# A change to a kernel

A Trainium2 kernel in Tile. Each change is traced through the code before it is run; then its result is given, and at the end why.

## The inputs

From the reference program:

~~~python
D_MODEL = 1024
BATCH = 1
SEQ = 256
DEPTH = 2
GRID_W = 64
CTX_LEN = 256
MLSTM_HEADS = 4
MLSTM_HEAD_DIM = D_MODEL // MLSTM_HEADS
D_MLSTM = MLSTM_HEADS * MLSTM_HEAD_DIM
MLSTM_CHUNK = 64
QK_CONV = 5
N_GATES = 2 * 2 * MLSTM_HEADS
FOURIER_GROUPS = 4
D_FOURIER = D_MODEL
FOURIER_GROUP_DIM = D_FOURIER // FOURIER_GROUPS
D_CONV = D_MODEL
DW_KERNEL = 31
D_FF = 2816
N_BRANCH = 3
D_BRANCH = D_MODEL
ALPHA = (2 * DEPTH) ** 0.25
BETA = (8 * DEPTH) ** -0.25
LN_EPS = 1e-5
IN_SIZES = (D_MLSTM, D_MLSTM, D_MLSTM, N_GATES, D_MLSTM, D_FOURIER, D_CONV, D_CONV, N_BRANCH * D_MODEL)
N_IN = sum(IN_SIZES)
N_QKVG = 3 * D_MLSTM + N_GATES
kernel_name = "hybrid_mlstm_fnet_conformer_prefix_dit"
_drawn_inputs = setup_inputs
def setup_inputs(seed: int = 0) -> dict:
    key = jax.random.key(seed)
    ks = jax.random.split(key, 24)
    nrm = lambda k, s: jax.random.normal(k, s, dtype=jnp.float32)
    i_bias = 0.1 * nrm(ks[10], (DEPTH, 2, 1, MLSTM_HEADS))
    f_bias = jnp.linspace(3.0, 6.0, MLSTM_HEADS, dtype=jnp.float32) + 0.1 * nrm(ks[11], (DEPTH, 2, 1, MLSTM_HEADS))
    return {
        "x": nrm(ks[0], (BATCH, SEQ, D_MODEL)),
        "c": nrm(ks[1], (BATCH, D_MODEL)),
        "ctx": nrm(ks[2], (BATCH, CTX_LEN, D_MODEL)),
        "c_ctx": nrm(ks[3], (D_MODEL,)),
        "w_ada": nrm(ks[4], (DEPTH, D_MODEL, 9 * D_MODEL)) * (0.5 * D_MODEL ** -0.5),
        "b_ada": 0.02 * nrm(ks[5], (DEPTH, 9 * D_MODEL)),
        "ln_g": 1.0 + 0.02 * nrm(ks[6], (DEPTH, 3, D_MODEL)),
        "ln_b": 0.02 * nrm(ks[7], (DEPTH, 3, D_MODEL)),
        "ffn_w1": nrm(ks[8], (DEPTH, 2, D_MODEL, D_FF)) * D_MODEL ** -0.5,
        "ffn_w3": nrm(ks[9], (DEPTH, 2, D_MODEL, D_FF)) * D_MODEL ** -0.5,
        "ffn_w2": nrm(ks[12], (DEPTH, 2, D_FF, D_MODEL)) * (D_FF ** -0.5 * BETA),
        "w_in": nrm(ks[13], (DEPTH, D_MODEL, N_IN)) * D_MODEL ** -0.5,
        "b_gates": jnp.concatenate([i_bias, f_bias], axis=2).reshape(DEPTH, N_GATES),
        "qk_conv_w": nrm(ks[14], (DEPTH, QK_CONV, 2 * D_MLSTM)) * QK_CONV ** -0.5,
        "mh_norm_g": 1.0 + 0.02 * nrm(ks[15], (DEPTH, D_MLSTM)),
        "dw_w": nrm(ks[16], (DEPTH, DW_KERNEL, D_CONV)) * DW_KERNEL ** -0.5,
        "dw_b": 0.02 * nrm(ks[17], (DEPTH, D_CONV)),
        "conv_norm_g": 1.0 + 0.02 * nrm(ks[18], (DEPTH, D_CONV)),
        "conv_norm_b": 0.02 * nrm(ks[19], (DEPTH, D_CONV)),
        "w_branch": nrm(ks[20], (DEPTH, N_BRANCH, D_BRANCH, D_MODEL)) * D_BRANCH ** -0.5,
        "w_out": nrm(ks[21], (DEPTH, D_MODEL, D_MODEL)) * (D_MODEL ** -0.5 * BETA),
    }
def setup_inputs(seed=0):
    import zlib
    import numpy as np
    out = dict(_drawn_inputs(seed))
    spreads = {}
    factors = {'ctx': 2.706,
     'c_ctx': 3.442,
     'b_ada': 5.534,
     'mh_norm_g': 49.999,
     'dw_b': 8.0,
     'conv_norm_g': 38.649,
     'conv_norm_b': 36.773}
    for name, (base, spread) in spreads.items():
        noise = np.random.default_rng([zlib.crc32(name.encode()), seed]).standard_normal(out[name].shape)
        drawn = base * np.exp(spread * noise) if base else spread * noise
        out[name] = jnp.asarray(drawn.astype(out[name].dtype))
    for name, factor in factors.items():
        out[name] = (out[name] * factor).astype(out[name].dtype)
    return out
~~~

## The kernel

This version passes the check below.

~~~python
import math
from contextlib import ExitStack
import numpy as np
import concourse.bass as bass
from concourse import mybir
F32 = mybir.dt.float32
F32R = mybir.dt.float32r
AF = mybir.ActivationFunctionType
ALU = mybir.AluOpType
PSUM = bass.MemoryType.PSUM
L = 2
P = 128
D = 1024
KT = 8
TX = 256
NH = 4
DH = 256
FF = 2816
FT = 22
GROUPS = [range(0, 6), range(6, 14), range(14, 22)]
QKC = 5
DWC = 31
ALPHA = (2 * L) ** 0.25
EPS = 1e-5
GRID_W = 64
C_ADA = 0
C_LNG = 72
C_LNB = 96
C_QK = 120
C_MH = 200
C_DW = 208
C_DWB = 456
C_CNG = 464
C_CNB = 472
C_BG = 480
NPC = 481
T_Q, T_K, T_O, T_F, T_CV, T_CG, T_MG = 0, 8, 16, 24, 32, 40, 48
NST = 72
XR = slice(0, TX)
CR = slice(TX, 2 * TX)
def hybrid_kernel(tc, x, ctx, pos, cc, wada, pcol, w1, w3, w2a, w2b, wst, wv, wg, wbr, wout, dft, idn, out):
    nc = tc.nc
    es = ExitStack()
    cst = es.enter_context(tc.tile_pool(name="cst", bufs=1))
    wp = es.enter_context(tc.tile_pool(name="wp", bufs=5))
    sp = es.enter_context(tc.tile_pool(name="sp", bufs=NSLOT))
    sm = es.enter_context(tc.tile_pool(name="sm", bufs=4))
    mmp = es.enter_context(tc.tile_pool(name="mmp", bufs=4, space=PSUM))
    atp = es.enter_context(tc.tile_pool(name="atp", bufs=4, space=PSUM))
    drp = es.enter_context(tc.tile_pool(name="drp", bufs=1, space=bass.MemoryType.DRAM))
    cnt = [0]
    def nm(s):
        cnt[0] += 1
        return f"{s}_{cnt[0]}"
    def slot(name, w=512, dt=F32):
        return sp.tile([P, 516], dt, tag="S", name=nm(name))[:, :w]
    def small(name, w):
        return sm.tile([P, w], F32, tag=f"{name}", name=nm(name))
    def bank(pool, name):
        return pool.tile([P, 512], F32, tag="ps", name=nm(name))
    act = nc.scalar.activation
    V = nc.vector
    PE = nc.tensor
    ident = cst.tile([P, P], F32, name="ident")
    nc.sync.dma_start(out=ident, in_=idn)
    sc = cst.tile([P, KT, 32], F32, name="sc")
    cct = cst.tile([P, KT, 2], F32, name="cct")
    nc.sync.dma_start(out=cct, in_=cc)
    pc = cst.tile([P, L, NPC], F32, name="pc")
    nc.sync.dma_start(out=pc, in_=pcol)
    onem = cst.tile([P, P], F32, name="onem")
    nc.gpsimd.memset(onem, 1.0 / D)
    ones = cst.tile([P, TX], F32, name="ones")
    nc.gpsimd.memset(ones, 1.0)
    mhalf = cst.tile([P, 8], F32, name="mhalf")
    nc.gpsimd.memset(mhalf, -0.5)
    nc.gpsimd.memset(sc, 0.0)
    act(sc[:, :, 0:2], cct, AF.Silu)
    RT = cst.tile([P, 512], F32, name="RT")
    RM = cst.tile([P, 512], F32, name="RM")
    me = cst.tile([P, 2], F32, name="me")
    nc.gpsimd.memset(RT, 0.0)
    nc.gpsimd.memset(RM, 0.0)
    nc.gpsimd.memset(me, 0.0)
    dfh = cst.tile([P, 2, 512], F32R, name="dfh")
    dfl = cst.tile([P, 2, 512], F32R, name="dfl")
    ada = [cst.tile([P, 9, 2, KT], F32, name=f"ada{l}") for l in range(L)]
    mod = [cst.tile([P, 3, 2, 2, KT], F32, name=f"mod{l}") for l in range(L)]
    lng = cst.tile([P, L, 2, 24], F32, name="lng")
    qkw = cst.tile([P, L, 80], F32, name="qkw")
    dww = cst.tile([P, L, 256], F32, name="dww")
    mhg = cst.tile([P, L, KT], F32, name="mhg")
    def col(l, c):
        return pc[:, l, c:c + 1]
    def prep_params():
        for l in range(L):
            V.tensor_scalar(lng[:, l, 0, :], pc[:, l, C_LNG:C_LNG + 24], ALPHA, None, op0=ALU.mult)
            V.tensor_scalar(lng[:, l, 1, :], pc[:, l, C_LNB:C_LNB + 24], ALPHA, None, op0=ALU.mult)
            V.tensor_copy(qkw[:, l, 0:40], pc[:, l, C_QK:C_QK + 40])
            V.tensor_scalar(qkw[:, l, 40:80], pc[:, l, C_QK + 40:C_QK + 80], DH ** -0.5, None, op0=ALU.mult)
            V.tensor_scalar(dww[:, l, 0:248], pc[:, l, C_DW:C_DW + 248], 0.5, None, op0=ALU.mult)
            V.tensor_scalar(mhg[:, l, :], pc[:, l, C_MH:C_MH + 8], 0.5, None, op0=ALU.mult)
    def prep_dft():
        for k in range(2):
            t = slot("dftr")
            nc.sync.dma_start(out=t, in_=dft[:, k, :])
            act(dfh[:, k, :], t, AF.Copy)
            V.tensor_tensor(dfl[:, k, :], t, dfh[:, k, :].bitcast(F32), op=ALU.subtract)
    queue = []
    busy = [False]
    def bg(n):
        if busy[0]:
            return
        busy[0] = True
        while n > 0 and queue:
            try:
                next(queue[0])
                n -= 1
            except StopIteration:
                queue.pop(0)
        busy[0] = False
    def flush():
        while queue:
            bg(1)
    rate = [0.0]
    debt = [0.0]
    def tick():
        debt[0] += rate[0]
        n = int(debt[0])
        debt[0] -= n
        bg(n)
    def wchunk(src, w=1024):
        tick()
        with tc.high_priority(offset=PRE):
            raw = wp.tile([P, 1024], F32, tag="raw", name=nm("raw"))[:, :w]
            nc.sync.dma_start(out=raw, in_=src)
            hi = wp.tile([P, 1024], F32R, tag="hi", name=nm("whi"))[:, :w]
            lo = wp.tile([P, 1024], F32R, tag="lo", name=nm("wlo"))[:, :w]
            act(hi, raw, AF.Copy)
            V.tensor_tensor(lo, raw, hi.bitcast(F32), op=ALU.subtract)
        return hi, lo
    def split_into(h, l, src):
        act(h, src, AF.Copy)
        V.tensor_tensor(l, src, h.bitcast(F32), op=ALU.subtract)
    def mm3(ps, W, X, ks, cs, first=True, last=True):
        n = len(ks)
        for i, kt in enumerate(ks):
            wh = W[0][:, i * P:(i + 1) * P]
            wl = W[1][:, i * P:(i + 1) * P]
            xh, xl = X[kt][0][:, cs], X[kt][1][:, cs]
            PE.matmul(ps, wh, xh, start=first and i == 0, stop=False)
            PE.matmul(ps, wh, xl, start=False, stop=False)
            PE.matmul(ps, wl, xh, start=False, stop=last and i == n - 1)
    def proj(tiles, X, nk, T, halves):
        parts = [XR, CR] if halves and T == 512 else [slice(0, T)]
        for r in parts:
            for ps, W, *x_only in tiles:
                if r == XR or not any(x_only):
                    mm3(ps[:, r], W, X, range(nk), r)
    def streams(T):
        return [(0, XR)] if T == TX else [(0, XR), (1, CR)]
    def ada_job(l, v):
        ps = bank(atp, "adaps")
        for kt in range(KT):
            raw = wp.tile([P, 1024], F32, tag="raw", name=nm("araw"))
            nc.sync.dma_start(out=raw, in_=wada[l, kt * P:(kt + 1) * P, v * D:(v + 1) * D])
            for j in range(4):
                PE.matmul(ps[32 * j:32 * j + 32, 0:256], sc[:, kt, :], raw[:, 256 * j:256 * j + 256],
                          start=kt == 0, stop=kt == KT - 1)
            yield
        rows = slot("adar", 256)
        act(rows, ps[:, 0:256], AF.Copy)
        pt = bank(atp, "adat")
        for hf in range(2):
            PE.transpose(pt[:, hf * P:(hf + 1) * P], rows[:, hf * P:(hf + 1) * P], ident)
        view = pt[:, 0:256].rearrange("p (hf j q) -> p j hf q", hf=2, j=4)
        for s in range(2):
            V.tensor_tensor(ada[l][:, v, s, :].rearrange("p (j hf) -> p j hf", hf=2), view[:, :, :, s],
                            pc[:, l, C_ADA + 8 * v:C_ADA + 8 * v + 8].rearrange("p (j hf) -> p j hf", hf=2),
                            op=ALU.add)
        sub, kind = divmod(v, 3)
        if kind == 2 and sub != 1:
            V.tensor_scalar(ada[l][:, v, :, :], ada[l][:, v, :, :], 0.5, None, op0=ALU.mult)
        if kind == 1:
            for s in range(2):
                sh, scl = ada[l][:, v - 1, s, :], ada[l][:, v, s, :]
                A, B = mod[l][:, sub, 0, s, :], mod[l][:, sub, 1, s, :]
                if l == 0 and sub == 0:
                    V.tensor_scalar(A, scl, 1.0, None, op0=ALU.add)
                    V.tensor_copy(B, sh)
                    continue
                pl, ps_ = (l, sub - 1) if sub else (l - 1, 2)
                g = pc[:, pl, C_LNG + 8 * ps_:C_LNG + 8 * ps_ + 8]
                b = pc[:, pl, C_LNB + 8 * ps_:C_LNB + 8 * ps_ + 8]
                V.scalar_tensor_tensor(A, scl, 1.0, g, op0=ALU.add, op1=ALU.mult)
                V.scalar_tensor_tensor(B, scl, 1.0, b, op0=ALU.add, op1=ALU.mult)
                V.tensor_tensor(B, B, sh, op=ALU.add)
        yield
    def modcol(l, sub, which, s, dt):
        return mod[l][:, sub, which, s, dt:dt + 1]
    def gatecol(l, sub, s, dt):
        return ada[l][:, 3 * sub + 2, s, dt:dt + 1]
    class Norm:
        def __init__(self):
            self.acc = {}
        def add(self, s, y):
            if s not in self.acc:
                a = self.acc[s] = slot("acc")
                act(a[:, 256:512], y, AF.Square)
                V.tensor_copy(a[:, 0:256], y)
                return
            a = self.acc[s]
            q = slot("sq", 256)
            act(q, y, AF.Square)
            V.tensor_tensor(a[:, 0:256], a[:, 0:256], y, op=ALU.add)
            V.tensor_tensor(a[:, 256:512], a[:, 256:512], q, op=ALU.add)
        def stats(self, s):
            ps = bank(atp, "lnps")
            PE.matmul(ps, onem, self.acc[s], start=True, stop=True)
            tr = slot("lnT")
            V.transpose(tr, ps)
            v = tr.rearrange("p (b j) -> p b j", j=32)
            red = small("lnred", 16)
            V.tensor_tensor(red[:, 0:8], v[:, 0:8, 0], v[:, 0:8, 0], op=ALU.mult)
            V.scalar_tensor_tensor(red[:, 8:16], v[:, 8:16, 0], EPS, red[:, 0:8], op0=ALU.add, op1=ALU.subtract)
            rr = small("lnrr", 16)
            nc.gpsimd.tensor_tensor(rr[:, 0:8], red[:, 8:16], mhalf, op=ALU.pow)
            V.scalar_tensor_tensor(rr[:, 8:16], v[:, 0:8, 0], -1.0, rr[:, 0:8], op0=ALU.mult, op1=ALU.mult)
            bc = slot("lnbc")
            V.transpose(bc.rearrange("p (b j) -> p b j", j=32), rr.unsqueeze(2).to_broadcast([P, 16, 32]))
            return bc
    def norm_tile(bc, y):
        V.tensor_tensor(y, y, bc[:, 0:256], op=ALU.mult)
        V.tensor_tensor(y, y, bc[:, 256:512], op=ALU.add)
    def new_operand(T):
        return [(slot("opH", T, F32R), slot("opL", T, F32R)) for _ in range(KT)]
    def modulate(src, U, dt, l, sub, s, r):
        u = slot("u", 256)
        act(u, src, AF.Identity, scale=modcol(l, sub, 0, s, dt), bias=modcol(l, sub, 1, s, dt))
        split_into(U[dt][0][:, r], U[dt][1][:, r], u)
    def ln_close(N, s, r, ys, l, j, nxt, U):
        with tc.high_priority(offset=HP):
            bc = N.stats(s)
        for dt in range(KT):
            y = ys[dt][:, r]
            norm_tile(bc, y)
            modulate(y, U, dt, nxt[0], nxt[1], s, r)
    later = []
    def rescale(ys, l, j, T):
        for dt in range(KT):
            y = ys[dt][:, 0:T]
            act(y, y, AF.Identity, scale=lng[:, l, 0, 8 * j + dt:8 * j + dt + 1],
                bias=lng[:, l, 1, 8 * j + dt:8 * j + dt + 1])
    def run_later():
        while later:
            later.pop(0)()
    def ln_output(N, ys, l, j):
        bc = N.stats(0)
        hs = []
        for dt in range(KT):
            y = ys[dt][:, XR]
            norm_tile(bc, y)
            act(y, y, AF.Identity, scale=col(l, C_LNG + 8 * j + dt), bias=col(l, C_LNB + 8 * j + dt))
            if dt % 4 == 3:
                for tt in range(2):
                    ps = bank(atp, "outps")
                    for i in range(4):
                        PE.transpose(ps[:, i * P:(i + 1) * P], ys[dt - 3 + i][:, tt * P:(tt + 1) * P], ident)
                    o = slot("outs")
                    act(o, ps, AF.Copy)
                    nc.sync.dma_start(out=out[tt * P:(tt + 1) * P, (dt - 3) * P:(dt + 1) * P], in_=o)
    def residual(ps, ys, dt, l, sub, s, r, psr):
        V.scalar_tensor_tensor(ys[dt][:, r], ps[:, psr], gatecol(l, sub, s, dt), ys[dt][:, r],
                               op0=ALU.mult, op1=ALU.add)
    def closing(srcs, ys, l, sub, T, get_chunk, X, ks, nxt, post):
        N = Norm()
        tail = TAIL if T == 512 else 0
        U = None
        for dt in range(KT - tail):
            ps = bank(mmp, "clo")
            mm3(ps[:, 0:T], get_chunk(dt), X, ks, slice(0, T))
            for s, r in streams(T):
                residual(ps, ys, dt, l, sub, s, r, r)
                N.add(s, ys[dt][:, r])
        if tail:
            W = {dt: get_chunk(dt) for dt in range(KT - tail, KT)}
            for s, r in streams(T):
                for dt in range(KT - tail, KT):
                    ps = bank(mmp, "clo")
                    mm3(ps[:, 0:256], W[dt], X, ks, r)
                    residual(ps, ys, dt, l, sub, s, r, slice(0, 256))
                    N.add(s, ys[dt][:, r])
        if nxt is None:
            ln_output(N, ys, l, sub)
            return None
        U = new_operand(T)
        for s, r in streams(T):
            ln_close(N, s, r, ys, l, sub, nxt, U)
        later.append(lambda: rescale(ys, l, sub, T))
        return U
    def ffn(l, i, X, ys, T, nxt):
        sub = 2 * i
        G = {}
        def gated(fts, halves=False):
            tiles = []
            for ft in fts:
                for w in (w1, w3):
                    tiles.append((bank(mmp, "ffps"), wchunk(w[l, i, ft])))
            proj(tiles, X, KT, T, halves)
            for n, ft in enumerate(fts):
                p1, p3 = tiles[2 * n][0], tiles[2 * n + 1][0]
                sg = slot("sg", T)
                act(sg, p1[:, 0:T], AF.Silu)
                V.tensor_tensor(sg, p3[:, 0:T], sg, op=ALU.mult)
                G[ft] = (slot("gh", T, F32R), slot("gl", T, F32R))
                split_into(G[ft][0], G[ft][1], sg)
        gated([0, 1], True)
        run_later()
        for ft in range(2, 7):
            gated([ft])
        for gi, grp in enumerate(GROUPS):
            def chunk(dt):
                if gi == 0:
                    return wchunk(w2a[l, i, dt], 768)
                return wchunk(w2b[l, i, gi - 1, dt])
            if gi == 2:
                U = closing(None, ys, l, sub, T, chunk, G, list(grp), nxt, None)
                break
            for dt in range(KT):
                ps = bank(mmp, "w2ps")
                mm3(ps[:, 0:T], chunk(dt), G, list(grp), slice(0, T))
                for s, r in streams(T):
                    residual(ps, ys, dt, l, sub, s, r, r)
            for ft in grp:
                del G[ft]
            for ft in range(grp[-1] + 2, min(grp[-1] + 10, FT)):
                gated([ft])
        return U
    def conv_taps(dst, src, wcols, n, T):
        dv = dst.rearrange("p (s t) -> p s t", t=TX)
        sv = src.rearrange("p (s t) -> p s t", t=TX)
        for j in range(n):
            o = j - n // 2
            if o == 0:
                continue
            a, b = max(0, -o), TX - max(0, o)
            V.scalar_tensor_tensor(dv[:, :, a:b], sv[:, :, a + o:b + o], wcols[:, j:j + 1], dv[:, :, a:b],
                                   op0=ALU.mult, op1=ALU.add)
            yield
    def mixer(l, X, ys, nxt):
        TQ = 512 if l == 0 else TX
        last = l == L - 1
        hs = drp.tile([KT, P, TQ], F32, name=f"hs{l}")
        cs = drp.tile([KT, P, TQ], F32, name=f"cs{l}")
        pg = bank(mmp, "gps")
        first = [(pg, wchunk(wg[l]))]
        early = {}
        for t in (T_K, T_K + 1, T_Q):
            early[t] = bank(mmp, "qk")
            first.append((early[t], wchunk(wst[l, t]), t == T_Q and last))
        proj(first, X, KT, 512, True)
        run_later()
        for dt in range(KT):
            nc.sync.dma_start(out=hs[dt], in_=ys[dt][:, 0:TQ])
        gs = slot("gs")
        act(gs, pg, AF.Identity, bias=col(l, C_BG))
        lf = slot("lf")
        mn = slot("mn")
        act(lf, gs, AF.Abs)
        act(lf, lf, AF.Exp, scale=-1.0)
        act(lf, lf, AF.Ln, bias=ones[:, 0:1])
        V.tensor_scalar(mn, gs, 0.0, None, op0=ALU.min)
        V.tensor_tensor(lf, mn, lf, op=ALU.subtract)
        RF = slot("RF")
        for s, r in ((1, CR), (0, XR)):
            for d in range(2):
                q = 64 * d
                def rev(ap):
                    return ap[:, ::-1] if d else ap
                V.tensor_tensor_scan(rev(RF[q:q + 4, r]), ones[q + 32:q + 36, :], rev(lf[q + 32:q + 36, r]), 0.0,
                                     op0=ALU.mult, op1=ALU.add)
                V.tensor_tensor(RT[q:q + 4, r], gs[q:q + 4, r], RF[q:q + 4, r], op=ALU.subtract)
                V.tensor_tensor_scan(rev(RM[q:q + 4, r]), rev(RT[q:q + 4, r]), rev(RT[q:q + 4, r]),
                                     0.0 if s else me[q:q + 4, 0:1], op0=ALU.max, op1=ALU.max)
                V.tensor_tensor(RT[q + 32:q + 36, r], RF[q:q + 4, r], RM[q:q + 4, r], op=ALU.add)
                if s:
                    e = r.start if d else r.stop - 1
                    V.tensor_tensor(me[q:q + 4, 0:1], RF[q:q + 4, e:e + 1], RM[q:q + 4, e:e + 1], op=ALU.add)
                    V.tensor_copy(me[q:q + 4, 1:2], RM[q:q + 4, e:e + 1])
        pt = bank(atp, "gt")
        for tt in range(4):
            PE.transpose(pt[:, tt * P:(tt + 1) * P], RT[:, tt * P:(tt + 1) * P], ident)
        pv = pt.rearrange("p (t d q) -> p t d q", t=4, d=2)
        acol = small("acol", 32).rearrange("p (t d h) -> p t d h", t=4, d=2)
        enm = small("enm", 32).rearrange("p (t d h) -> p t d h", t=4, d=2)
        V.tensor_copy(acol, pv[:, :, :, 0:4])
        act(enm, pv[:, :, :, 32:36], AF.Exp, scale=-1.0)
        E = small("E", 16)
        idv = ident.rearrange("p (d q) -> p d q", d=2)[:, :, 0:4]
        for n in range(2):
            V.tensor_scalar(E[:, 8 * n:8 * n + 8].rearrange("p (d h) -> p d h", d=2), idv, me[:, 1 - n:2 - n], None,
                            op0=ALU.mult)
        pe = bank(atp, "pe")
        PE.matmul(pe[:, 0:16], ones[:, 0:P], E, start=True, stop=True)
        mend = small("mend", 16)
        V.tensor_copy(mend, pe[:, 0:16])
        tokw = small("tokw", 16).rearrange("p (t d h) -> p t d h", t=2, d=2)
        mb = mend[:, 0:8].rearrange("p (d h) -> p d h", d=2)
        for t in range(2):
            V.tensor_tensor(tokw[:, t], acol[:, 2 + t], mb, op=ALU.subtract)
        act(tokw, tokw, AF.Exp)
        NC = Norm()
        def conv_job(dt):
            pcv = bank(mmp, "cv")
            proj([(pcv, wchunk(wst[l, T_CV + dt]))], X, KT, TQ, False)
            yield
            pcg = bank(mmp, "cg")
            proj([(pcg, wchunk(wst[l, T_CG + dt]))], X, KT, TQ, False)
            yield
            z = slot("cz", TQ)
            act(z, pcg[:, 0:TQ], AF.Tanh, scale=0.5)
            V.scalar_tensor_tensor(z, z, 1.0, pcv[:, 0:TQ], op0=ALU.add, op1=ALU.mult)
            y = slot("cy", TQ)
            wc = dww[:, l, 31 * dt:31 * dt + 31]
            act(y, z, AF.Identity, scale=wc[:, 15:16], bias=col(l, C_DWB + dt))
            for n, _ in enumerate(conv_taps(y, z, wc, DWC, TQ)):
                if n % 2:
                    yield
            for s, r in streams(TQ):
                NC.add(s, y[:, r])
            nc.sync.dma_start(out=cs[dt], in_=y)
            yield
        for dt in range(KT):
            queue.append(conv_job(dt))
        rate[0] = 136.0 / 60
        Ha = [slot("ha", TQ) for _ in range(KT)]
        Vt = {}
        def qk_tile(t, tile, T):
            if t + tile in early:
                ps = early.pop(t + tile)
            else:
                ps = bank(mmp, "qk")
                proj([(ps, wchunk(wst[l, t + tile]))], X, KT, T, False)
            o = slot("qk", T)
            w = qkw[:, l, 5 * (t + tile):5 * (t + tile) + 5]
            act(o, ps[:, 0:T], AF.Identity, scale=w[:, 2:3])
            for _ in conv_taps(o, ps[:, 0:T], w, QKC, T):
                pass
            return o
        def v_pair(hp):
            Ws = [wchunk(wv[l, hp, c]) for c in range(4)]
            for t0 in (0, 2):
                pss = [bank(mmp, "v") for _ in range(2)]
                for kt in range(KT):
                    wh, wl = (w[:, (kt % 2) * 512:(kt % 2) * 512 + 512] for w in Ws[kt // 2])
                    for ps, tt in zip(pss, (t0, t0 + 1)):
                        xh, xl = (a[:, tt * P:(tt + 1) * P] for a in X[kt])
                        PE.matmul(ps, xh, wh, start=kt == 0, stop=False)
                        PE.matmul(ps, xh, wl, start=False, stop=False)
                        PE.matmul(ps, xl, wh, start=False, stop=kt == KT - 1)
                for ps, tt in zip(pss, (t0, t0 + 1)):
                    v = slot("v", 516)
                    vv = v.rearrange("p (h e) -> p h e", h=2)
                    act(vv[:, :, 0:256], ps.rearrange("p (h e) -> p h e", h=2), AF.Copy)
                    V.tensor_scalar(vv[:, :, 256:258], vv[:, :, 0:2], 1.0, 1.0, op0=ALU.min, op1=ALU.max)
                    Vt[2 * hp, tt] = v[:, 0:257]
                    Vt[2 * hp + 1, tt] = v[:, 258:515]
        def states(h, kT):
            pk = bank(atp, "pk")
            for st in range(2):
                for kt in range(2):
                    PE.transpose(pk[:, st * 256 + kt * P:st * 256 + kt * P + P],
                                 kT[kt][:, TX + st * P:TX + (st + 1) * P], ident)
            ktok = slot("ktok")
            act(ktok, pk, AF.Copy)
            C = []
            for d in range(2):
                vw = slot("vw", 516)
                for st in range(2):
                    V.tensor_scalar(vw[:, st * 258:st * 258 + 257], Vt[h, 2 + st], tokw[:, st, d, h:h + 1], None,
                                    op0=ALU.mult)
                c = slot("C", 516)
                for kt in range(2):
                    ps = bank(atp, "cps")
                    for st in range(2):
                        PE.matmul(ps[:, 0:257], ktok[:, st * 256 + kt * P:st * 256 + kt * P + P],
                                  vw[:, st * 258:st * 258 + 257], start=st == 0, stop=st == 1)
                    act(c[:, kt * 258:kt * 258 + 257], ps[:, 0:257], AF.Copy)
                C.append(c)
            return C
        def attend(h, s, qT, kT, C, so):
            c0 = TX * s
            pS = bank(atp, "pS")
            for st in range(2):
                for kt in range(2):
                    PE.matmul(pS[:, st * 256:(st + 1) * 256], kT[kt][:, c0 + st * P:c0 + (st + 1) * P],
                              qT[kt][:, c0:c0 + 256], start=kt == 0, stop=kt == 1)
            lay = [[(0, 0, 256), (256, 128, 128)], [(0, 0, 128), (128, 0, 256)]]
            Pm, qW = [], []
            for d in range(2):
                pb = bank(atp, "pb")
                PE.matmul(pb[:, 0:256], ident[:, 64 * d + h:64 * d + h + 1].to_broadcast([P, P]), RM[:, c0:c0 + 256],
                          start=True, stop=True)
                pm = slot("pm", 384)
                for st, (c, t, n) in enumerate(lay[d]):
                    act(pm[:, c:c + n], pb[:, t:t + n], AF.Exp, scale=-1.0, bias=acol[:, 2 * s + st, d, h:h + 1])
                    dc = c + (st * P - t)
                    sgn = -1 if d else 1
                    nc.gpsimd.affine_select(pm[:, dc:dc + P], pm[:, dc:dc + P], pattern=[[sgn, P]],
                                            compare_op=ALU.is_ge, fill=0.0, base=0, channel_multiplier=-sgn)
                    V.tensor_tensor(pm[:, c:c + n], pS[:, st * 256 + t:st * 256 + t + n], pm[:, c:c + n], op=ALU.mult)
                Pm.append(pm)
                if s == 0:
                    w = slot("wd", 256)
                    act(w, pb[:, 0:256], AF.Exp, scale=-1.0, bias=mend[:, 8 + 4 * d + h:9 + 4 * d + h])
                    qw = slot("qw")
                    for kt in range(2):
                        V.tensor_tensor(qw[:, kt * 256:(kt + 1) * 256], qT[kt][:, 0:256], w, op=ALU.mult)
                    qW.append(qw)
            hh = slot("hh")
            for tt in range(2):
                ho = hh[:, tt * 256:(tt + 1) * 256]
                rc = small("rc", 2)
                for d in range(2):
                    pn = bank(atp, "pn")
                    terms = []
                    for st, (c, t, n) in enumerate(lay[d]):
                        if t <= tt * P < t + n:
                            cc_ = c + tt * P - t
                            terms.append((Pm[d][:, cc_:cc_ + P], Vt[h, 2 * s + st]))
                    if s == 0:
                        for kt in range(2):
                            terms.append((qW[d][:, kt * 256 + tt * P:kt * 256 + (tt + 1) * P],
                                          C[d][:, kt * 258:kt * 258 + 257]))
                    for n, (a, b) in enumerate(terms):
                        PE.matmul(pn[:, 0:257], a, b, start=n == 0, stop=n == len(terms) - 1)
                    act(rc[:, d:d + 1], pn[:, 256:257], AF.Abs)
                    V.tensor_scalar(rc[:, d:d + 1], rc[:, d:d + 1], enm[:, 2 * s + tt, d, h:h + 1], None, op0=ALU.max)
                    V.reciprocal(rc[:, d:d + 1], rc[:, d:d + 1])
                    if d == 0:
                        act(ho, pn[:, 0:256], AF.Copy, scale=rc[:, 0:1])
                    else:
                        V.scalar_tensor_tensor(ho, pn[:, 0:256], rc[:, 1:2], ho, op0=ALU.mult, op1=ALU.add)
                st6 = small("st6", 6)
                mv = small("mv", 2)
                V.bn_stats(st6, ho)
                V.bn_aggr(mv, st6)
                rs = small("rs", 2)
                V.tensor_scalar(rs[:, 0:1], mv[:, 1:2], EPS, None, op0=ALU.add)
                nc.gpsimd.tensor_tensor(rs[:, 1:2], rs[:, 0:1], mhalf[:, 0:1], op=ALU.pow)
                V.tensor_scalar(ho, ho, mv[:, 0:1], rs[:, 1:2], op0=ALU.subtract, op1=ALU.mult)
            pT = bank(atp, "pT")
            for vt in range(2):
                for tt in range(2):
                    PE.transpose(pT[:, vt * 256 + tt * P:vt * 256 + tt * P + P],
                                 hh[:, tt * 256 + vt * P:tt * 256 + vt * P + P], ident)
            for vt in range(2):
                V.tensor_tensor(Ha[2 * h + vt][:, c0:c0 + 256], pT[:, vt * 256:(vt + 1) * 256],
                                so[vt][:, c0:c0 + 256], op=ALU.mult)
        for h in range(NH):
            kT = [qk_tile(T_K, 2 * h + i, 512) for i in range(2)]
            if h % 2 == 0:
                v_pair(h // 2)
            qT = [qk_tile(T_Q, 2 * h + i, TQ) for i in range(2)]
            so = []
            for i in range(2):
                dt = 2 * h + i
                ps = bank(mmp, "o")
                proj([(ps, wchunk(wst[l, T_O + dt]))], X, KT, TQ, False)
                o = slot("so", TQ)
                act(o, ps[:, 0:TQ], AF.Tanh, scale=0.5)
                act(o, o, AF.Identity, scale=mhg[:, l, dt:dt + 1], bias=mhg[:, l, dt:dt + 1])
                so.append(o)
            C = states(h, kT)
            for s, r in reversed(streams(TQ)):
                attend(h, s, qT, kT, C, so)
        merged = [None] * KT
        def branch(b, H):
            for dt in range(KT):
                pm_ = bank(mmp, "mg")
                proj([(pm_, wchunk(wst[l, T_MG + 8 * b + dt]))], X, KT, TQ, False)
                th = slot("th", TQ)
                act(th, pm_[:, 0:TQ], AF.Tanh, scale=0.5)
                pb_ = bank(mmp, "br")
                proj([(pb_, wchunk(wbr[l, b, dt]))], H, KT, TQ, False)
                if b == 0:
                    merged[dt] = slot("mrg", TQ)
                    V.scalar_tensor_tensor(merged[dt], th, 1.0, pb_[:, 0:TQ], op0=ALU.add, op1=ALU.mult)
                else:
                    V.scalar_tensor_tensor(th, th, 1.0, pb_[:, 0:TQ], op0=ALU.add, op1=ALU.mult)
                    V.tensor_tensor(merged[dt], merged[dt], th, op=ALU.add)
        def operand_of(src):
            U = []
            for dt in range(KT):
                U.append((slot("opH", TQ, F32R), slot("opL", TQ, F32R)))
                split_into(U[dt][0], U[dt][1], src[dt])
            return U
        branch(0, operand_of(Ha))
        del Ha
        Hb = []
        for g in range(4):
            fT = []
            for i in range(2):
                ps = bank(mmp, "f")
                proj([(ps, wchunk(wst[l, T_F + 2 * g + i]))], X, KT, TQ, False)
                f = (slot("fh", TQ, F32R), slot("fl", TQ, F32R))
                split_into(f[0], f[1], ps[:, 0:TQ])
                fT.append(f)
            PQ = []
            for tt in range(TQ // P):
                ps = bank(atp, "pq")
                for ct in range(2):
                    fh, fl = (a[:, tt * P:(tt + 1) * P] for a in fT[ct])
                    PE.matmul(ps, fh, dfh[:, ct, :], start=ct == 0, stop=False)
                    PE.matmul(ps, fh, dfl[:, ct, :], start=False, stop=False)
                    PE.matmul(ps, fl, dfh[:, ct, :], start=False, stop=ct == 1)
                pq = (slot("pqh", 512, F32R), slot("pql", 512, F32R))
                act(pq[0][:, 0:256], ps[:, 0:256], AF.Copy)
                act(pq[0][:, 256:512], ps[:, 256:512], AF.Copy, scale=-1.0)
                V.tensor_tensor(pq[1][:, 0:256], ps[:, 0:256], pq[0][:, 0:256].bitcast(F32), op=ALU.subtract)
                V.scalar_tensor_tensor(pq[1][:, 256:512], ps[:, 256:512], -1.0, pq[0][:, 256:512].bitcast(F32),
                                       op0=ALU.mult, op1=ALU.subtract)
                PQ.append(pq)
            for jt in range(2):
                ps = bank(atp, "hb")
                for s, r in streams(TQ):
                    n = 0
                    for tt in range(2):
                        for part in range(2):
                            o = part * 256
                            ph, pl = (a[:, o + jt * P:o + jt * P + P] for a in PQ[2 * s + tt])
                            ch, cl = (a[:, tt, o:o + 256] for a in (dfh, dfl))
                            PE.matmul(ps[:, r], ph, ch, start=n == 0, stop=False)
                            PE.matmul(ps[:, r], ph, cl, start=False, stop=False)
                            PE.matmul(ps[:, r], pl, ch, start=False, stop=n == 3)
                            n += 1
                hb = (slot("opH", TQ, F32R), slot("opL", TQ, F32R))
                split_into(hb[0], hb[1], ps[:, 0:TQ])
                Hb.append(hb)
        branch(1, Hb)
        del Hb
        flush()
        rate[0] = 0.0
        bcs = [NC.stats(s) for s, r in streams(TQ)]
        Hc = []
        for dt in range(KT):
            y = slot("cn", TQ)
            nc.sync.dma_start(out=y, in_=cs[dt])
            for s, r in streams(TQ):
                norm_tile(bcs[s], y[:, r])
            act(y, y, AF.Silu, scale=col(l, C_CNG + dt), bias=col(l, C_CNB + dt))
            hc = (slot("opH", TQ, F32R), slot("opL", TQ, F32R))
            split_into(hc[0], hc[1], y)
            Hc.append(hc)
        branch(2, Hc)
        del Hc
        M = []
        ys = []
        for dt in range(KT):
            m = (slot("opH", TQ, F32R), slot("opL", TQ, F32R))
            act(m[0], merged[dt], AF.Copy, scale=0.5)
            V.scalar_tensor_tensor(m[1], merged[dt], 0.5, m[0].bitcast(F32), op0=ALU.mult, op1=ALU.subtract)
            M.append(m)
            merged[dt] = None
            y = slot("y", TQ)
            nc.sync.dma_start(out=y, in_=hs[dt])
            ys.append(y)
        U = closing(None, ys, l, 1, TQ, lambda dt: wchunk(wout[l, dt]), M, range(KT), nxt, None)
        return U, ys
    def run_now(job):
        for _ in job:
            pass
    run_now(ada_job(0, 0))
    run_now(ada_job(0, 1))
    prep_params()
    U = new_operand(512)
    ys = []
    for dt in range(KT):
        y = slot("y")
        nc.sync.dma_start(out=y[:, XR], in_=x[:, dt, :])
        nc.sync.dma_start(out=y[:, CR], in_=ctx[:, dt, :])
        p = slot("pos", 256)
        nc.sync.dma_start(out=p, in_=pos[:, dt, :])
        V.tensor_tensor(y[:, XR], y[:, XR], p, op=ALU.add)
        for s, r in streams(512):
            modulate(y[:, r], U, dt, 0, 0, s, r)
        act(y, y, AF.Copy, scale=ALPHA)
        ys.append(y)
    queue.extend(ada_job(0, v) for v in range(2, 9))
    rate[0] = 1.0
    U = ffn(0, 0, U, ys, 512, (0, 1))
    flush()
    rate[0] = 0.0
    prep_dft()
    U, ys = mixer(0, U, ys, (0, 2))
    queue.extend(ada_job(1, v) for v in range(9))
    rate[0] = 1.25
    U = ffn(0, 1, U, ys, 512, (1, 0))
    flush()
    U = ffn(1, 0, U, ys, 512, (1, 1))
    U, ys = mixer(1, U, ys, (1, 2))
    ffn(1, 1, U, ys, TX, None)
    es.close()
NSLOT = 54
PRE = 400
HP = 300
TAIL = 4
def _tiles(w, cols):
    *lead, K, M = w.shape
    n = len(lead)
    a = w.reshape(*lead, K // P, P, M // cols, cols)
    a = a.transpose(*range(n), n + 2, n + 1, n, n + 3)
    return np.ascontiguousarray(a).reshape(*lead, M // cols, P, K // P * cols)
def _cols(a):
    *lead, K = a.shape
    a = a.reshape(*lead, K // P, P)
    return np.moveaxis(a, -1, 0)
def _sincos(rows, cols, d):
    quarter = d // 4
    f = np.float32
    omega = f(1.0) / (f(10000.0) ** (np.arange(quarter, dtype=f) / f(quarter)))
    r = np.arange(rows, dtype=f)[:, None] * omega
    c = np.arange(cols, dtype=f)[:, None] * omega
    re = np.concatenate([np.sin(r), np.cos(r)], axis=-1)
    ce = np.concatenate([np.sin(c), np.cos(c)], axis=-1)
    emb = np.concatenate([np.broadcast_to(re[:, None, :], (rows, cols, d // 2)),
                          np.broadcast_to(ce[None, :, :], (rows, cols, d // 2))], axis=-1)
    return emb.reshape(rows * cols, d).astype(f)
def _feature_major(a):
    return np.ascontiguousarray(a.T.reshape(KT, P, -1).transpose(1, 0, 2))
def layout(i):
    i = {k: np.asarray(v) for k, v in i.items()}
    a = {}
    a["x"] = _feature_major(i["x"][0])
    a["ctx"] = _feature_major(i["ctx"][0])
    a["pos"] = _feature_major(_sincos(TX // GRID_W, GRID_W, D))
    a["cc"] = np.ascontiguousarray(np.stack([_cols(i["c"][0]), _cols(i["c_ctx"])], axis=-1))
    a["wada"] = np.ascontiguousarray(i["w_ada"])
    pc = np.zeros((P, L, NPC), np.float32)
    pc[:, :, C_ADA:C_ADA + 72] = _cols(i["b_ada"])
    pc[:, :, C_LNG:C_LNG + 24] = _cols(i["ln_g"]).reshape(P, L, 24)
    pc[:, :, C_LNB:C_LNB + 24] = _cols(i["ln_b"]).reshape(P, L, 24)
    pc[:, :, C_QK:C_QK + 80] = _cols(i["qk_conv_w"]).transpose(0, 1, 3, 2).reshape(P, L, 80)
    pc[:, :, C_MH:C_MH + 8] = _cols(i["mh_norm_g"])
    pc[:, :, C_DW:C_DW + 248] = _cols(i["dw_w"]).transpose(0, 1, 3, 2).reshape(P, L, 248)
    pc[:, :, C_DWB:C_DWB + 8] = _cols(i["dw_b"])
    pc[:, :, C_CNG:C_CNG + 8] = _cols(i["conv_norm_g"])
    pc[:, :, C_CNB:C_CNB + 8] = _cols(i["conv_norm_b"])
    g = np.zeros((L, D, P), np.float32)
    for n in range(4):
        pc[32 * n:32 * n + 4, :, C_BG] = i["b_gates"][:, 4 * n:4 * n + 4].T
        g[:, :, 32 * n:32 * n + 4] = i["w_in"][:, :, 3 * D + 4 * n:3 * D + 4 * n + 4]
    a["pcol"] = pc
    a["w1"] = _tiles(i["ffn_w1"], P)
    a["w3"] = _tiles(i["ffn_w3"], P)
    w2 = i["ffn_w2"]
    a["w2a"] = _tiles(w2[:, :, 0:6 * P], P)
    a["w2b"] = np.ascontiguousarray(_tiles(w2[:, :, 6 * P:].reshape(L, 2, 2, 8 * P, D), P))
    w_in = i["w_in"]
    o = 3 * D + 16
    keep = [w_in[:, :, 0:2 * D], w_in[:, :, o:]]
    a["wst"] = np.concatenate([_tiles(w, P) for w in keep], axis=1)
    v = w_in[:, :, 2 * D:3 * D].reshape(L, 4, 2, P, 2, 512)
    a["wv"] = np.ascontiguousarray(v.transpose(0, 4, 1, 3, 2, 5)).reshape(L, 2, 4, P, 1024)
    a["wg"] = _tiles(g, P)[:, 0]
    a["wbr"] = _tiles(i["w_branch"], P)
    a["wout"] = _tiles(i["w_out"], P)
    n = np.arange(TX)
    ang = 2 * math.pi * ((n[:, None] * n[None, :]) % TX) / TX
    tab = np.concatenate([np.cos(ang), np.sin(ang)], axis=1) / 16.0
    a["dft"] = np.ascontiguousarray(tab.astype(np.float32).reshape(2, P, 512).transpose(1, 0, 2))
    a["idn"] = np.eye(P, dtype=np.float32)
    return {k: np.ascontiguousarray(v) for k, v in a.items()}
NAMES = ["x", "ctx", "pos", "cc", "wada", "pcol", "w1", "w3", "w2a", "w2b", "wst", "wv", "wg", "wbr", "wout", "dft",
         "idn"]
def kernel(**inputs):
    import concourse.bacc as bacc
    from concourse.bass_utils import run_bass_kernel_spmd
    from concourse.tile import TileContext
    arrays = {f"in_{k}_dram": v for k, v in layout(inputs).items()}
    nc = bacc.Bacc("TRN2", target_bir_lowering=False, num_devices=1)
    aps = []
    for k in NAMES:
        v = arrays[f"in_{k}_dram"]
        aps.append(nc.dram_tensor(f"in_{k}_dram", v.shape, mybir.dt.from_np(v.dtype), kind="ExternalInput").ap())
    o = nc.dram_tensor("out_0_dram", (TX, D), F32, kind="ExternalOutput").ap()
    with TileContext(nc) as tc:
        hybrid_kernel(tc, *aps, o)
    r = run_bass_kernel_spmd(nc, [arrays], core_ids=[0])
    return r.results[0]["out_0_dram"].reshape(1, TX, D)
~~~

## The check

Each version is built for the chip and then run in the instruction-level simulator with its race detector on. The run must end, and the outputs must be finite and agree with the reference within bounds. A version can fail by a data race, a semaphore race, a deadlock, NaN or inf, wrong values, a read of memory that it has not written, or a refusal by the build. The simulator fills memory that was never written with NaN and refuses most reads of bytes that still belong to an earlier tile. Tile gives a tile its slot at its first write; tiles of one tag take their slots in the order in which the code first writes them, while other ready work may be reordered; a deadlock over slots is found when the kernel is built. The race detector takes semaphore waits and drains, with what follows from them, as order. Queue order serves between TensorE's matmuls and transposes, except in the row-tile case below; on another engine it does not order a compute instruction's write after an earlier compute instruction's read, whatever the distance. It also counts as data races, when nothing orders them, two engines on one PSUM bank and 32-partition quadrant, reads included; two matmuls from different row tiles of one tiling mode into one bank and quadrant; and two Pool instructions in which different Q7 cores both read or both write the same 16 partitions, the cores being counted from each operand's start partition. A wait on an engine's compute instruction covers its earlier compute instructions. Most reads of SBUF or PSUM bytes last written under another tensor's name are refused, padding included.

## Change 1, to the kernel above

~~~diff
--- before.py
+++ after.py
@@ -42,8 +42,8 @@
     nc = tc.nc
     es = ExitStack()
     cst = es.enter_context(tc.tile_pool(name="cst", bufs=1))
-    wp = es.enter_context(tc.tile_pool(name="wp", bufs=5))
-    sp = es.enter_context(tc.tile_pool(name="sp", bufs=NSLOT))
+    wp = es.enter_context(tc.tile_pool(name="wp", bufs=4))
+    sp = es.enter_context(tc.tile_pool(name="sp", bufs=1))
     sm = es.enter_context(tc.tile_pool(name="sm", bufs=4))
     mmp = es.enter_context(tc.tile_pool(name="mmp", bufs=4, space=PSUM))
     atp = es.enter_context(tc.tile_pool(name="atp", bufs=4, space=PSUM))
@@ -53,7 +53,11 @@
         cnt[0] += 1
         return f"{s}_{cnt[0]}"
     def slot(name, w=512, dt=F32):
-        return sp.tile([P, 516], dt, tag="S", name=nm(name))[:, :w]
+        return sp.tile([P, 516], dt, tag="S", bufs=NS, name=nm(name))[:, :w]
+    def aslot(name, w=512, dt=F32):
+        return sp.tile([P, 516], dt, tag="A", bufs=NA, name=nm(name))[:, :w]
+    def own(name, bufs, w=512, full=512):
+        return sp.tile([P, full], F32, tag=name, bufs=bufs, name=nm(name))[:, :w]
     def small(name, w):
         return sm.tile([P, w], F32, tag=f"{name}", name=nm(name))
     def bank(pool, name):
@@ -102,7 +106,7 @@
             V.tensor_scalar(mhg[:, l, :], pc[:, l, C_MH:C_MH + 8], 0.5, None, op0=ALU.mult)
     def prep_dft():
         for k in range(2):
-            t = slot("dftr")
+            t = aslot("dftr")
             nc.sync.dma_start(out=t, in_=dft[:, k, :])
             act(dfh[:, k, :], t, AF.Copy)
             V.tensor_tensor(dfl[:, k, :], t, dfh[:, k, :].bitcast(F32), op=ALU.subtract)
@@ -168,7 +172,7 @@
                 PE.matmul(ps[32 * j:32 * j + 32, 0:256], sc[:, kt, :], raw[:, 256 * j:256 * j + 256],
                           start=kt == 0, stop=kt == KT - 1)
             yield
-        rows = slot("adar", 256)
+        rows = own("lnT", 2, 256)
         act(rows, ps[:, 0:256], AF.Copy)
         pt = bank(atp, "adat")
         for hf in range(2):
@@ -205,19 +209,19 @@
             self.acc = {}
         def add(self, s, y):
             if s not in self.acc:
-                a = self.acc[s] = slot("acc")
+                a = self.acc[s] = own("acc", 3)
                 act(a[:, 256:512], y, AF.Square)
                 V.tensor_copy(a[:, 0:256], y)
                 return
             a = self.acc[s]
-            q = slot("sq", 256)
+            q = own("sq", 2, 256, 256)
             act(q, y, AF.Square)
             V.tensor_tensor(a[:, 0:256], a[:, 0:256], y, op=ALU.add)
             V.tensor_tensor(a[:, 256:512], a[:, 256:512], q, op=ALU.add)
         def stats(self, s):
             ps = bank(atp, "lnps")
             PE.matmul(ps, onem, self.acc[s], start=True, stop=True)
-            tr = slot("lnT")
+            tr = own("lnT", 2)
             V.transpose(tr, ps)
             v = tr.rearrange("p (b j) -> p b j", j=32)
             red = small("lnred", 16)
@@ -226,7 +230,7 @@
             rr = small("lnrr", 16)
             nc.gpsimd.tensor_tensor(rr[:, 0:8], red[:, 8:16], mhalf, op=ALU.pow)
             V.scalar_tensor_tensor(rr[:, 8:16], v[:, 0:8, 0], -1.0, rr[:, 0:8], op0=ALU.mult, op1=ALU.mult)
-            bc = slot("lnbc")
+            bc = own("lnbc", 2)
             V.transpose(bc.rearrange("p (b j) -> p b j", j=32), rr.unsqueeze(2).to_broadcast([P, 16, 32]))
             return bc
     def norm_tile(bc, y):
@@ -235,12 +239,10 @@
     def new_operand(T):
         return [(slot("opH", T, F32R), slot("opL", T, F32R)) for _ in range(KT)]
     def modulate(src, U, dt, l, sub, s, r):
-        u = slot("u", 256)
+        u = own("u", 3, 256, 256)
         act(u, src, AF.Identity, scale=modcol(l, sub, 0, s, dt), bias=modcol(l, sub, 1, s, dt))
         split_into(U[dt][0][:, r], U[dt][1][:, r], u)
-    def ln_close(N, s, r, ys, l, j, nxt, U):
-        with tc.high_priority(offset=HP):
-            bc = N.stats(s)
+    def ln_close(bc, s, r, ys, nxt, U):
         for dt in range(KT):
             y = ys[dt][:, r]
             norm_tile(bc, y)
@@ -266,7 +268,7 @@
                     ps = bank(atp, "outps")
                     for i in range(4):
                         PE.transpose(ps[:, i * P:(i + 1) * P], ys[dt - 3 + i][:, tt * P:(tt + 1) * P], ident)
-                    o = slot("outs")
+                    o = aslot("outs")
                     act(o, ps, AF.Copy)
                     nc.sync.dma_start(out=out[tt * P:(tt + 1) * P, (dt - 3) * P:(dt + 1) * P], in_=o)
     def residual(ps, ys, dt, l, sub, s, r, psr):
@@ -282,6 +284,7 @@
             for s, r in streams(T):
                 residual(ps, ys, dt, l, sub, s, r, r)
                 N.add(s, ys[dt][:, r])
+        bcs = {}
         if tail:
             W = {dt: get_chunk(dt) for dt in range(KT - tail, KT)}
             for s, r in streams(T):
@@ -290,12 +293,13 @@
                     mm3(ps[:, 0:256], W[dt], X, ks, r)
                     residual(ps, ys, dt, l, sub, s, r, slice(0, 256))
                     N.add(s, ys[dt][:, r])
+                bcs[s] = N.stats(s)
         if nxt is None:
             ln_output(N, ys, l, sub)
             return None
         U = new_operand(T)
         for s, r in streams(T):
-            ln_close(N, s, r, ys, l, sub, nxt, U)
+            ln_close(bcs[s] if s in bcs else N.stats(s), s, r, ys, nxt, U)
         later.append(lambda: rescale(ys, l, sub, T))
         return U
     def ffn(l, i, X, ys, T, nxt):
@@ -309,10 +313,10 @@
             proj(tiles, X, KT, T, halves)
             for n, ft in enumerate(fts):
                 p1, p3 = tiles[2 * n][0], tiles[2 * n + 1][0]
-                sg = slot("sg", T)
+                sg = aslot("sg", T)
                 act(sg, p1[:, 0:T], AF.Silu)
                 V.tensor_tensor(sg, p3[:, 0:T], sg, op=ALU.mult)
-                G[ft] = (slot("gh", T, F32R), slot("gl", T, F32R))
+                G[ft] = (aslot("gh", T, F32R), slot("gl", T, F32R))
                 split_into(G[ft][0], G[ft][1], sg)
         gated([0, 1], True)
         run_later()
@@ -362,16 +366,16 @@
         run_later()
         for dt in range(KT):
             nc.sync.dma_start(out=hs[dt], in_=ys[dt][:, 0:TQ])
-        gs = slot("gs")
+        gs = aslot("gs")
         act(gs, pg, AF.Identity, bias=col(l, C_BG))
-        lf = slot("lf")
-        mn = slot("mn")
+        lf = aslot("lf")
+        mn = aslot("mn")
         act(lf, gs, AF.Abs)
         act(lf, lf, AF.Exp, scale=-1.0)
         act(lf, lf, AF.Ln, bias=ones[:, 0:1])
         V.tensor_scalar(mn, gs, 0.0, None, op0=ALU.min)
         V.tensor_tensor(lf, mn, lf, op=ALU.subtract)
-        RF = slot("RF")
+        RF = aslot("RF")
         for s, r in ((1, CR), (0, XR)):
             for d in range(2):
                 q = 64 * d
@@ -417,10 +421,10 @@
             pcg = bank(mmp, "cg")
             proj([(pcg, wchunk(wst[l, T_CG + dt]))], X, KT, TQ, False)
             yield
-            z = slot("cz", TQ)
+            z = own("cz", 1, TQ)
             act(z, pcg[:, 0:TQ], AF.Tanh, scale=0.5)
             V.scalar_tensor_tensor(z, z, 1.0, pcv[:, 0:TQ], op0=ALU.add, op1=ALU.mult)
-            y = slot("cy", TQ)
+            y = own("cy", 2, TQ)
             wc = dww[:, l, 31 * dt:31 * dt + 31]
             act(y, z, AF.Identity, scale=wc[:, 15:16], bias=col(l, C_DWB + dt))
             for n, _ in enumerate(conv_taps(y, z, wc, DWC, TQ)):
@@ -471,15 +475,15 @@
                 for kt in range(2):
                     PE.transpose(pk[:, st * 256 + kt * P:st * 256 + kt * P + P],
                                  kT[kt][:, TX + st * P:TX + (st + 1) * P], ident)
-            ktok = slot("ktok")
+            ktok = aslot("ktok")
             act(ktok, pk, AF.Copy)
             C = []
             for d in range(2):
-                vw = slot("vw", 516)
+                vw = aslot("vw", 516)
                 for st in range(2):
                     V.tensor_scalar(vw[:, st * 258:st * 258 + 257], Vt[h, 2 + st], tokw[:, st, d, h:h + 1], None,
                                     op0=ALU.mult)
-                c = slot("C", 516)
+                c = aslot("C", 516)
                 for kt in range(2):
                     ps = bank(atp, "cps")
                     for st in range(2):
@@ -501,7 +505,7 @@
                 pb = bank(atp, "pb")
                 PE.matmul(pb[:, 0:256], ident[:, 64 * d + h:64 * d + h + 1].to_broadcast([P, P]), RM[:, c0:c0 + 256],
                           start=True, stop=True)
-                pm = slot("pm", 384)
+                pm = aslot("pm", 384)
                 for st, (c, t, n) in enumerate(lay[d]):
                     act(pm[:, c:c + n], pb[:, t:t + n], AF.Exp, scale=-1.0, bias=acol[:, 2 * s + st, d, h:h + 1])
                     dc = c + (st * P - t)
@@ -511,13 +515,13 @@
                     V.tensor_tensor(pm[:, c:c + n], pS[:, st * 256 + t:st * 256 + t + n], pm[:, c:c + n], op=ALU.mult)
                 Pm.append(pm)
                 if s == 0:
-                    w = slot("wd", 256)
+                    w = aslot("wd", 256)
                     act(w, pb[:, 0:256], AF.Exp, scale=-1.0, bias=mend[:, 8 + 4 * d + h:9 + 4 * d + h])
-                    qw = slot("qw")
+                    qw = aslot("qw")
                     for kt in range(2):
                         V.tensor_tensor(qw[:, kt * 256:(kt + 1) * 256], qT[kt][:, 0:256], w, op=ALU.mult)
                     qW.append(qw)
-            hh = slot("hh")
+            hh = aslot("hh")
             for tt in range(2):
                 ho = hh[:, tt * 256:(tt + 1) * 256]
                 rc = small("rc", 2)
@@ -579,7 +583,7 @@
             for dt in range(KT):
                 pm_ = bank(mmp, "mg")
                 proj([(pm_, wchunk(wst[l, T_MG + 8 * b + dt]))], X, KT, TQ, False)
-                th = slot("th", TQ)
+                th = aslot("th", TQ)
                 act(th, pm_[:, 0:TQ], AF.Tanh, scale=0.5)
                 pb_ = bank(mmp, "br")
                 proj([(pb_, wchunk(wbr[l, b, dt]))], H, KT, TQ, False)
@@ -603,7 +607,7 @@
             for i in range(2):
                 ps = bank(mmp, "f")
                 proj([(ps, wchunk(wst[l, T_F + 2 * g + i]))], X, KT, TQ, False)
-                f = (slot("fh", TQ, F32R), slot("fl", TQ, F32R))
+                f = (aslot("fh", TQ, F32R), aslot("fl", TQ, F32R))
                 split_into(f[0], f[1], ps[:, 0:TQ])
                 fT.append(f)
             PQ = []
@@ -614,7 +618,7 @@
                     PE.matmul(ps, fh, dfh[:, ct, :], start=ct == 0, stop=False)
                     PE.matmul(ps, fh, dfl[:, ct, :], start=False, stop=False)
                     PE.matmul(ps, fl, dfh[:, ct, :], start=False, stop=ct == 1)
-                pq = (slot("pqh", 512, F32R), slot("pql", 512, F32R))
+                pq = (aslot("pqh", 512, F32R), aslot("pql", 512, F32R))
                 act(pq[0][:, 0:256], ps[:, 0:256], AF.Copy)
                 act(pq[0][:, 256:512], ps[:, 256:512], AF.Copy, scale=-1.0)
                 V.tensor_tensor(pq[1][:, 0:256], ps[:, 0:256], pq[0][:, 0:256].bitcast(F32), op=ALU.subtract)
@@ -644,7 +648,7 @@
         bcs = [NC.stats(s) for s, r in streams(TQ)]
         Hc = []
         for dt in range(KT):
-            y = slot("cn", TQ)
+            y = aslot("cn", TQ)
             nc.sync.dma_start(out=y, in_=cs[dt])
             for s, r in streams(TQ):
                 norm_tile(bcs[s], y[:, r])
@@ -679,7 +683,7 @@
         y = slot("y")
         nc.sync.dma_start(out=y[:, XR], in_=x[:, dt, :])
         nc.sync.dma_start(out=y[:, CR], in_=ctx[:, dt, :])
-        p = slot("pos", 256)
+        p = own("sq", 2, 256, 256)
         nc.sync.dma_start(out=p, in_=pos[:, dt, :])
         V.tensor_tensor(y[:, XR], y[:, XR], p, op=ALU.add)
         for s, r in streams(512):
@@ -701,7 +705,8 @@
     U, ys = mixer(1, U, ys, (1, 2))
     ffn(1, 1, U, ys, TX, None)
     es.close()
-NSLOT = 54
+NS = 41
+NA = 12
 PRE = 400
 HP = 300
 TAIL = 4
~~~

### Trace

1. Hunks in order.
- Pools: `wp` bufs 5 to 4 (tags raw, hi, lo); `sp` default bufs 1.
- `slot` tag S gets `NS`; new `aslot` (tag A, `NA`); new `own` (per-name tags).
- `prep_dft`: dftr to A. `ada_job`: rows to tag lnT (2).
- `Norm`: acc (3), sq (2), lnT (2), lnbc (2). `modulate`: u (3).
- `ln_close` takes `bc`; `high_priority` block dropped. outs to A.
- `closing`: `N.stats(s)` moves into the tail loop.
- `ffn`: sg and gh to A, gl stays in S.
- Mixer: gs, lf, mn, RF, ktok, vw, C, pm, wd, qw, hh, th, fh, fl, pqh, pql, cn to A; cz (1), cy (2) own.
- pos to tag sq. `NS = 41`, `NA = 12`.

2. Space, bytes per partition. Before: S 54×2064 = 111,456; wp 3×5×4096 = 61,440; total 172,896. After: S 41×2064 = 84,624; A 12×2064 = 24,768; acc, lnT, lnbc, cz, cy 10×2048 = 20,480; sq, u 5×1024 = 5,120; wp 49,152; total 184,144. Growth is 11,248. Unchanged `cst`: pc 3,848, dfh/dfl 8,192, RT/RM 4,096, dww 2,048, ident, onem, ones, sc 3,072, ada, mod, lng, qkw about 3,000, so about 24,500; `sm` about 2,500. Sum about 211,000. The Trainium skill page "SBUF — State Buffer" gives about 208 KiB (212,992) usable. The margin is about 2 KiB, so the sum is redone exactly.

3. Exact sum, rows padded to 32 bytes. 2064 pads to 2080: S 85,280, A 24,960; own 25,600; wp 49,152; subtotal 184,992. cst: ident 512, sc 1024, cct 64, pc 3872, onem 512, ones 1024, mhalf 32, RT/RM 4096, me 32, dfh/dfl 8192, ada 1152, mod 768, lng 384, qkw 640, dww 2048, mhg 64 = 24,416. sm ×4: lnred, lnrr, E, mend, tokw 64 each, acol, enm 128 each, rc, st6, mv, rs 32 each = 704×4 = 2,816. Total 212,224, which is about 600 under about 212,800. It fits on these figures; the allocator's exact limit is not printed.

4. Tag S in `ffn`, T=512. Held: X 16 + ys 8 = 24. gl tiles: `G[ft]` lives until its group's w2 matmuls end. After `for ft in range(2, 7)`: 7 live. Group 0 frees 0–5; `range(7, 15)` brings 6–14 live, 9. Group 1 frees 6–13; `range(15, 22)` leaves 14–21, 8. Peak 33; in `closing`, U's 16 are written after X's last read: 8+8+16 = 32. Under 41.

5. Tag A in `ffn`. gh peaks at 9 (ft 6–14), plus the current sg: 10. In `gated([0, 1], True)`: sg, gh, sg, gh = 4. Each sg dies at its `split_into`. If slots come from a free pool, 10 ≤ 12 holds. With in-order first writes, a free slot exists at each write, because stale sg slots are released by earlier instructions.

6. Does wp at 4 suffice? `gated([0, 1], True)` holds 4 hi/lo pairs across both halves; mixer `first` holds 4; `v_pair` `Ws` 4; `closing` tail `W` holds TAIL = 4. Each is exactly 4. Inside `wchunk`, `tick()` may run a background job before the allocation. In `ada_job` only raw is taken, released by its four matmuls. In `conv_job`, `wchunk(wst[l, T_CV + dt])` takes hi/lo: in `v_pair`, during the fourth `wchunk`, three Ws are live, the job takes the fourth slot, its `proj` follows at once and frees it, then the fourth W takes it. `rate[0] = 136.0 / 60` lets two steps run; each frees before the next. Five are never needed. During mixer(1)'s `first`, the queue is empty after `flush()`.

7. Tag acc (3). Mixer: NC holds 2 until `bcs = [NC.stats(s) ...]`; `closing`'s N comes after that. `ffn` closing holds 2; NC of the following mixer starts later. Peak 2 live, closed.

8. Tag lnT (2), lnbc (2). rows dies at the two transposes into `pt`; tr dies after `red`, `rr`. In the tail, `bcs[0]` and `bcs[1]` take both lnbc slots, read in `ln_close`; the next `stats` comes a sub-layer later. For T=256, `tail` is 0 and `N.stats(s)` is evaluated in the call; `ln_output` calls its own. `stats(s)` follows all eight `N.add(s, ...)`: dt 0–3 in the first loop, 4–7 in the tail. `bc` values are as before.

9. atp banks with the moved stats. An `ada_job` paused mid-way holds `adaps`; lnps is read by `V.transpose(tr, ps)` at once; 4 banks suffice. Tail chunks are fetched before stats, so no tick intervenes.

10. cz (1), cy (2). z is last read by `conv_taps` of the same job; jobs run one after another through `queue[0]`. y is read by `NC.add` and the store to `cs[dt]`. pos under sq: written by DMA, read by one add. No cycle.

11. Tag A in attention, s=0. gs, lf, mn, RF are dead by then. C 2, pm 2, qw 2, wd 1, hh 1 = 8; ktok and vw die in `states`. Fine.

12. Tag A in the Fourier loop, layer 0, TQ=512. fT holds 4 until the last `pq` matmuls (tt=3); PQ holds 8 until the hb matmuls. At tt=3 the matmuls finish before pq is written, so 4+6 live, then 12 at most. Exactly within 12. conv jobs use no A slot.

13. Tag S in mixer(0). X 16 lives until `branch(2, Hc)`. ys: read by the `hs` stores, then replaced; freed by last access. Attention: X 16, Ha 8, kT 2, qT 2, so 2, v 4 = 34; `v_pair(1)` comes after head 1's reads end. `branch(0, operand_of(Ha))`: X 16 + Ha 8 + operand 16 = 40, Ha freeing as it goes; then X 16 + operand 16 + merged 8 = 40. Fourier: X 16 + merged 8 + Hb 16 = 40. Branch 2: X 16 + merged 8 + Hc 16 = 40. All ≤ 41.

14. After branch 2: X and Hc free; M 16 + ys 8 + merged 8 = 32. `closing`: U is written after M's last matmul in program order; even together, M 16 + ys 8 + U 16 = 40. Start: U 16 + y 8 = 24. Fine.

15. Reordering risk. Background work with S tiles is gone from the queue: `conv_job` and `ada_job` use own tags only. First writes per tag follow program order, and each count above fits in program order, so no slot cycle follows from the printed lines. The dropped `high_priority` changes priority only; Tile still derives waits from data.

16. New names and first reads. rows writes and reads `[:, 0:256]` only; tr is fully written by the transpose; p covers 256 of 256; cz, cy are read over TQ as written. `V.tensor_scalar(vv[:, :, 256:258], ...)` is unchanged. No operand changes engine or memory space. F32R and F32 share tag A as they shared S.

17. Weighing. No fault follows from the printed lines. The tightest places: SBUF margin of about 600 bytes (step 3), A at 12 of 12 in the Fourier loop, closed by `NA = 12`, S at 40 of 41, and wp at exactly 4, closed because each `conv_job` `proj` directly follows its `wchunk`. A slot deadlock or space refusal remains possible; the forecast is a pass.

Verdict before the run: it passes the check (chance of passing: 62 in 100).

### Result

The version passed the check.

## Why change 1 passed

A near version deadlocked:

~~~text
DeadlockException: Deadlock detected!
Tile opH_1237_7570 (needed by I-7572, InstActivation from kernel.py::147) is waiting for a slot of tag 'S' of pool 'sp' (bufs=38); all of that tag's slots are held by mrg_1012_6082, mrg_1032_6221, mrg_1044_6300, mrg_1054_6376, mrg_1064_6452, mrg_1084_6591, mrg_1096_6670, mrg_1106_6746, opH_1132_6903, opH_1135_6932, opH_1172_7158, opH_1175_7187, opH_1204_7353, opH_1207_7382, opH_1234_7541, opH_516_3320, opH_518_3322, opH_520_3324, opH_522_3326, opH_524_3328, opH_526_3330, opH_528_3332, opH_530_3334, opL_1133_6904, opL_1136_6933, opL_1173_7159, opL_1176_7188, opL_1205_7354, opL_1208_7383, opL_12 [cut]
[cut]
~~~

From that version to this one:

~~~diff
--- before.py
+++ after.py
@@ -706,6 +706,6 @@
     ffn(1, 1, U, ys, TX, None)
     es.close()
-NS = 38
-NA = 14
+NS = 41
+NA = 12
 PRE = 400
 HP = 300
~~~

The deciding place is the slot count of tag S in the first mixer, with `TQ = 512`. The rule comes from the code and the check: tiles of one tag are first written in program order, so the tag needs as many slots as tiles that must be alive together, because their last reads come only after work that needs the newest one. The operand `X` holds 16 tiles until the last `T_MG` projection of `branch(2, Hc)`. The 8 `merged` tiles live from `branch(0, ...)` to the `M` loop. The Fourier loop appends 8 `hb` pairs, 16 tiles, all read by each `wbr` projection of `branch(1, Hb)`. The total is 16 + 8 + 16 = 40, and `NS = 41` covers it.

The near version had `NS = 38`. Its message lists 8 `mrg` tiles, 8 early `opH` tiles (`opH_516_3320` to `opH_530_3334`, likely `X`) and 7 later ones (`opH_1132_6903` to `opH_1234_7541`, likely `Hb`); the `opL` list is cut. With their partners that is 8 + 16 + 14 = 38. `opH_1237_7570`, likely the eighth pair's high half, is the 39th. The holders free only after `branch(1, Hb)` or later, which needs that pair, so the build deadlocks and gives no program.

The same diff lowers `NA` from 14 to 12: `fT` (4) plus `PQ` (8) is at most 12. The pass is the simulator's; a chip was not run.

The trace in hindsight. Step 13 decided it: X 16 + merged 8 + Hb 16 = 40 against `NS = 41`, the count the near version broke at 38. Its two sums of 40 for `branch(0, ...)` are upper bounds, not needs: each `Ha` tile frees at its `split_into`, `merged[7]` is written after the operand's last read, and the near version passed that branch with 38 slots, as the 8 `mrg` holders show. Step 6's "lets two steps run" is short: `136.0 / 60` with the carried `debt` runs two or three steps, which leaves the `wp` count unchanged because each `proj` directly follows its `wchunk`.

Step 12's "12 at most. Exactly within 12" is an upper bound, not the need: `fT` is last read by the `tt=3` matmuls, before that `pq` pair is written, so the peak is 4 + 6 = 10. Step 17's "A at 12 of 12" overstates accordingly.

Step 3 rested on a guess: 32-byte row padding and an unprinted allocator limit. Its sum recounts to 212,224. The result settles the two doubts of step 17: the build found space and found no slot cycle, including `wp` at 4.

To carry over. When one shared slot tag is split into several smaller tags, recount for each tag the tiles alive together at every phase, including operands held across whole branches (here `X`, `merged` and `Hb`), and compare the peak with that tag's `bufs`.
